# Down-projection weight staging: a third raw buffer with its own load semaphores, and an earlier start for the first down-projection splits

A Trainium2 kernel in raw Bass, reviewed for correctness before it was run.

## The reference

~~~python
import math
import jax, jax.numpy as jnp
from jax import lax
import numpy as np
D_MODEL = 1024
BATCH = 1
SEQ = 1024
DEPTH = 2
GLA_HEADS = 4
GLA_DV = D_MODEL // 8
GLA_DK = GLA_DV // 2
GLA_LOWRANK = 16
GLA_TAU = 16.0
GLA_CHUNK = 64
DIFF_HEADS = 4
DIFF_DV = D_MODEL // 8
DIFF_DQK = DIFF_DV // 2
Q_BLOCK = 128
REL_BUCKETS = 32
REL_MAX_DIST = 128
MIX_WIDTH = GLA_HEADS * GLA_DV + DIFF_HEADS * DIFF_DV
D_FF = -(-8 * D_MODEL // (3 * 256)) * 256
RMS_EPS = 1e-6
IN_SIZES = [
    GLA_HEADS * GLA_DK,
    GLA_HEADS * GLA_DK,
    GLA_HEADS * GLA_DV,
    GLA_HEADS * GLA_DV,
    GLA_LOWRANK,
    DIFF_HEADS * 2 * DIFF_DQK,
    DIFF_HEADS * 2 * DIFF_DQK,
    DIFF_HEADS * DIFF_DV,
]
IN_WIDTH = sum(IN_SIZES)
IN_SPLITS = [int(s) for s in np.cumsum(IN_SIZES)[:-1]]
kernel_name = "hymba_gla_diffattn_t5bias_sandwich_adaln"
def rms_norm(x, g):
    xf = x.astype(jnp.float32)
    y = xf * lax.rsqrt(jnp.mean(xf * xf, axis=-1, keepdims=True) + RMS_EPS)
    return (y * g.astype(jnp.float32)).astype(x.dtype)
def t5_bucket(rel):
    max_exact = REL_BUCKETS // 2
    n = jnp.maximum(rel, 0)
    nf = jnp.maximum(n, 1).astype(jnp.float32)
    large = max_exact + (jnp.log(nf / max_exact) / math.log(REL_MAX_DIST / max_exact)
                         * (REL_BUCKETS - max_exact)).astype(jnp.int32)
    large = jnp.minimum(large, REL_BUCKETS - 1)
    return jnp.where(n < max_exact, n, large)
def gla_chunked(q, k, v, log_a):
    B, S, H, dk = q.shape
    dv = v.shape[-1]
    C = GLA_CHUNK
    N = S // C
    def blk(t):
        return t.astype(jnp.float32).reshape(B, N, C, H, t.shape[-1]).transpose(0, 3, 1, 2, 4)
    q, k, v, log_a = blk(q) * (dk ** -0.5), blk(k), blk(v), blk(log_a)
    b = jnp.cumsum(log_a, axis=3)
    b_last = b[:, :, :, -1:, :]
    q_e = q * jnp.exp(b)
    k_e = k * jnp.exp(-b)
    causal = jnp.tril(jnp.ones((C, C), dtype=bool))
    a_intra = jnp.where(causal, jnp.einsum('bhncd,bhnjd->bhncj', q_e, k_e), 0.0)
    o_intra = jnp.einsum('bhncj,bhnjv->bhncv', a_intra, v)
    u = jnp.einsum('bhncd,bhncv->bhndv', k * jnp.exp(b_last - b), v)
    decay = jnp.exp(b_last[:, :, :, 0, :])
    def step(state, inp):
        u_n, d_n = inp
        return d_n[..., None] * state + u_n, state
    _, s_prev = lax.scan(step, jnp.zeros((B, H, dk, dv), jnp.float32),
                         (jnp.moveaxis(u, 2, 0), jnp.moveaxis(decay, 2, 0)))
    s_prev = jnp.moveaxis(s_prev, 0, 2)
    o = o_intra + jnp.einsum('bhncd,bhndv->bhncv', q_e, s_prev)
    return o.transpose(0, 2, 3, 1, 4).reshape(B, S, H, dv)
def diff_attention(q, k, v, rel_bias, lam):
    S = q.shape[1]
    scale = DIFF_DQK ** -0.5
    bias_tab = rel_bias.astype(jnp.float32)
    outs = []
    for i in range(S // Q_BLOCK):
        q0 = i * Q_BLOCK
        end = q0 + Q_BLOCK
        s = jnp.einsum('bqhmd,bkhmd->bhmqk', q[:, q0:end], k[:, :end]).astype(jnp.float32) * scale
        rel = jnp.arange(q0, end)[:, None] - jnp.arange(end)[None, :]
        bias = jnp.transpose(bias_tab[t5_bucket(rel)], (2, 0, 1))
        s = s + bias[None, :, None]
        s = jnp.where(rel >= 0, s, -jnp.inf)
        p = jax.nn.softmax(s, axis=-1)
        a = p[:, :, 0] - lam * p[:, :, 1]
        outs.append(jnp.einsum('bhqk,bkhv->bqhv', a.astype(v.dtype), v[:, :end]))
    return jnp.concatenate(outs, axis=1)
def token_mixer(h, w_in, w_gla_gate, b_gla_gate, gla_norm, diff_lambda, diff_norm,
                rel_bias, w_out, lam_init):
    B, S, _ = h.shape
    proj = h @ w_in
    gq, gk, gv, gr, ga, dq, dk, dv = jnp.split(proj, IN_SPLITS, axis=-1)
    log_a = jax.nn.log_sigmoid((ga @ w_gla_gate + b_gla_gate).astype(jnp.float32)) / GLA_TAU
    o_g = gla_chunked(gq.reshape(B, S, GLA_HEADS, GLA_DK), gk.reshape(B, S, GLA_HEADS, GLA_DK),
                      gv.reshape(B, S, GLA_HEADS, GLA_DV), log_a.reshape(B, S, GLA_HEADS, GLA_DK))
    o_g = rms_norm(o_g, gla_norm) * jax.nn.silu(gr.reshape(B, S, GLA_HEADS, GLA_DV).astype(jnp.float32))
    lf = diff_lambda.astype(jnp.float32)
    lam = jnp.exp(jnp.sum(lf[0] * lf[1])) - jnp.exp(jnp.sum(lf[2] * lf[3])) + lam_init
    o_d = diff_attention(dq.reshape(B, S, DIFF_HEADS, 2, DIFF_DQK), dk.reshape(B, S, DIFF_HEADS, 2, DIFF_DQK),
                         dv.reshape(B, S, DIFF_HEADS, DIFF_DV), rel_bias, lam)
    o_d = rms_norm(o_d.astype(jnp.float32), diff_norm) * (1.0 - lam_init)
    o = jnp.concatenate([o_g.reshape(B, S, -1), o_d.reshape(B, S, -1)], axis=-1).astype(h.dtype)
    return o @ w_out
def swiglu(h, w_gate_up, w_down):
    gate, up = jnp.split(h @ w_gate_up, 2, axis=-1)
    return (jax.nn.silu(gate) * up) @ w_down
def setup_inputs(seed: int = 0) -> dict:
    key = jax.random.key(seed)
    ks = jax.random.split(key, 16)
    f32 = jnp.float32
    nrm = lambda k, shape, s: jax.random.normal(k, shape, f32) * s
    return {
        "x": nrm(ks[0], (BATCH, SEQ, D_MODEL), 1.0),
        "c": nrm(ks[1], (BATCH, D_MODEL), 1.0),
        "w_mod": nrm(ks[2], (DEPTH, D_MODEL, 6 * D_MODEL), 0.5 * D_MODEL ** -0.5),
        "b_mod": nrm(ks[3], (DEPTH, 6 * D_MODEL), 0.02),
        "norm_gains": 1.0 + nrm(ks[4], (DEPTH, 4, D_MODEL), 0.05),
        "w_in": nrm(ks[5], (DEPTH, D_MODEL, IN_WIDTH), D_MODEL ** -0.5),
        "w_gla_gate": nrm(ks[6], (DEPTH, GLA_LOWRANK, GLA_HEADS * GLA_DK), GLA_LOWRANK ** -0.5),
        "b_gla_gate": nrm(ks[7], (DEPTH, GLA_HEADS * GLA_DK), 0.1),
        "gla_norm": 1.0 + nrm(ks[8], (DEPTH, GLA_DV), 0.05),
        "diff_lambda": nrm(ks[9], (DEPTH, 4, DIFF_DQK), 0.1),
        "diff_norm": 1.0 + nrm(ks[10], (DEPTH, DIFF_DV), 0.05),
        "rel_bias": nrm(ks[11], (REL_BUCKETS, DIFF_HEADS), 0.5),
        "w_out": nrm(ks[12], (DEPTH, MIX_WIDTH, D_MODEL), MIX_WIDTH ** -0.5),
        "w_gate_up": nrm(ks[13], (DEPTH, D_MODEL, 2 * D_FF), D_MODEL ** -0.5),
        "w_down": nrm(ks[14], (DEPTH, D_FF, D_MODEL), D_FF ** -0.5),
    }
def reference(x, c, w_mod, b_mod, norm_gains, w_in, w_gla_gate, b_gla_gate, gla_norm,
              diff_lambda, diff_norm, rel_bias, w_out, w_gate_up, w_down):
    cond = jax.nn.silu(c)
    for l in range(DEPTH):
        lam_init = 0.8 - 0.6 * math.exp(-0.3 * l)
        mod = (cond @ w_mod[l] + b_mod[l])[:, None, :]
        sh1, sc1, g1, sh2, sc2, g2 = jnp.split(mod, 6, axis=-1)
        h = rms_norm(x, norm_gains[l, 0]) * (1.0 + sc1) + sh1
        y = token_mixer(h, w_in[l], w_gla_gate[l], b_gla_gate[l], gla_norm[l], diff_lambda[l],
                        diff_norm[l], rel_bias, w_out[l], lam_init)
        x = x + g1 * rms_norm(y, norm_gains[l, 1])
        h = rms_norm(x, norm_gains[l, 2]) * (1.0 + sc2) + sh2
        y = swiglu(h, w_gate_up[l], w_down[l])
        x = x + g2 * rms_norm(y, norm_gains[l, 3])
    return x
_drawn_inputs = setup_inputs
def setup_inputs(seed=0):
    import zlib
    import numpy as np
    out = dict(_drawn_inputs(seed))
    spreads = {}
    factors = {'b_gla_gate': 3.736, 'gla_norm': 4.142, 'diff_lambda': 4.811, 'diff_norm': 3.144}
    for name, (base, spread) in spreads.items():
        noise = np.random.default_rng([zlib.crc32(name.encode()), seed]).standard_normal(out[name].shape)
        drawn = base * np.exp(spread * noise) if base else spread * noise
        out[name] = __import__('jax').numpy.asarray(drawn.astype(out[name].dtype))
    for name, factor in factors.items():
        out[name] = (out[name] * factor).astype(out[name].dtype)
    return out
~~~

## The kernel before

This version passed the check below.

Parts that the change does not touch are left out, as marked.

~~~python
import math
import numpy as np
import concourse.bass as bass
from concourse import mybir
from contextlib import ExitStack
F32 = mybir.dt.float32
F32R = mybir.dt.float32r
ACT = mybir.ActivationFunctionType
ALU = mybir.AluOpType
AX = mybir.AxisListType
D = 1024
S = 1024
L = 2
P = 128
KT = D // P
NT = S // P
HALF = 512
LOW = 16
DK = 64
DV = 128
CH = 64
HEADS = 4
FF = -(-8 * D // (3 * 256)) * 256
JT = FF // P
W_IN = 3088
C_GQ, C_GK, C_GV, C_GR, C_GA, C_DQ, C_DV = 0, 256, 512, 1024, 1536, 1552, 2576
EPS = 1e-6
BUCKETS, MAX_DIST = 32, 128
MASKED = -3.0e38
NEAR = 2 * P
N_GA, N_GK0, N_WG, N_GK1, N_GQ0, N_GQ1 = range(6)
N_GV = 6
N_GR = N_GV + 4
N_DQK = N_GR + 4
N_DV = N_DQK + 8
N_OUT = N_DV + 4
N_FF = N_OUT + KT
N_DOWN = N_FF + 2 * JT
GROUPS = ((0, 1, 2), (3, 4, 5), (6, 7))
DSTEPS = len(GROUPS) * JT
SLOTS = N_DOWN + DSTEPS
MODS = 6 * KT
SLOT = KT * P
assert SLOTS % 2 == 0
P_A, P_B, P_G = 0, 8, 16
P_GN, P_DN, P_LAM, P_BG, NPAR = 48, 49, 50, 51, 53
R_BM, R_GAIN, R_REST, NKEPT = 0, MODS, MODS + 4 * KT, MODS + 4 * KT + 5
MOD1 = 2 * KT
MOD2 = MODS - MOD1
CHUNKS = MOD1 + MOD2
MRING = 4
Y_PAIR = ((0, 1, 2, 3, 0, 1, 0, 1), (0, 1, 2, 3, 0, 1, 2, 3))
T_PAIR = ((2, 2, 2, 0, 1, 0, 2, 3), (2, 2, 3, 2, 3, 2, 3, 2))
T_AFTER = ((2, 2, 2, 4, 5, 4, 6, 7), (2, 2, 3, 2, 3, 2, 3, 2))
VK = 4
C_ID, C_MASK, C_LAM = 0, P, 2 * P
NCONST = 2 * P + 2 * L
NROW = 2 * (KT * 4) + 2 * L
def layer_constants():
# ... lines 60 to 80 left out
def build(nc, x, c, w_mod, b_mod, gains, w_in, w_gate, b_gate, gla_norm, lam_w, diff_norm,
          rel_bias, w_out, w_gu, w_down, consts, onehot, skew, gates, out):
    ctx = ExitStack()
    with ctx:
# ... lines 85 to 93 left out
        def sem(name):
            return ctx.enter_context(nc.semaphore(name))
# ... lines 96 to 98 left out
        F = sb("F", [P, JT * S])
        W = sb("W", [P, 5 * 1024])
# ... lines 101 to 112 left out
        ps = ctx.enter_context(nc.psum_tensor("ps", [P, 8, 512], F32))
# ... lines 114 to 124 left out
               [W[:, 4096:5120].rearrange("p (a n) -> p a n", a=8), acts[:, 0:8, 2 * P:3 * P]]]
        xn = [[F[:, 12288:13312], F[:, 13312:14336]], [block4(0), block4(4)]]
        vt = [[F[:, 14336:15360], F[:, 15360:16384]], [block4(8), block4(12)]]
        junk = [F[:, 20480:21504], block4(16)]
        def col_tile(tile, c, k):
            if c:
                return tile[:, k // 2, k % 2 * P:k % 2 * P + P]
            return tile[:, k * P:k * P + P]
        def as_k(tile, c):
            return tile.rearrange("p a (b n) -> p a b n", n=P) if c else tile.rearrange(
                "p (a b n) -> p a b n", b=2, n=P)
        def wres(k, z):
            return wo_a[:, k, z, :] if k < 6 else wo_b[:, k - 6, z, :]
        def wdown(s, z):
            if s % 4 < 2:
                return wsp[:, s % 4, z, :].rearrange("p (a n) -> p a n", n=2 * P)
            k = 4 * (s % 4 - 2)
            return hT[:, z, k:k + 4, 6 * P:8 * P]
        def aslot(g, k, z):
            w = P * len(GROUPS[g])
            at = (2 * (k % 2) + z) * 3 * P if g < 2 else (2 * (k % 4) + z) * 2 * P
            return asp[:, at:at + w]
        Wd = W[:, 0:256]
        We = [W[:, 256 + 256 * i:512 + 256 * i] for i in range(3)]
        Wqe = [[W[:, 1024 + 512 * r + 256 * z:1280 + 512 * r + 256 * z] for z in range(2)]
               for r in range(2)]
        Wke, Wkd, Wkn = W[:, 2048:2304], W[:, 2304:2560], W[:, 2560:2816]
        Wvt = W[:, 2816:3328]
        Wam = W[:, 3584:4096]
        Wsq = Wam
        Ws = [W[:, 4096 + 256 * i:4352 + 256 * i] for i in range(4)]
        Wq, Wj = [W[:, 0:1024], W[:, 4096:5120]], W[:, 3072:3200]
        Wf = [W[:, 3200 + 32 * z:3232 + 32 * z] for z in range(6)]
# ... lines 158 to 160 left out
        own_sum = [F[:, P * q:P * q + P] for q in range(MOD2)]
        next_ring = [F[:, (JT - 2 + z) * S:(JT - 1 + z) * S] for z in range(2)]
        next_sums = W[:, 3072:3072 + MOD1 * P]
        next_acc = [W[:, 3072 + SLOT * z:3072 + SLOT * z + SLOT] for z in range(MOD1 // KT)]
        rows_in, lam_in = F[:, 21504:21760], F[:, 21760:22272]
        bias_rows = W[:, 0:HEADS * 3 * P]
        cols, lam_prod = W[:, 1536:1792], W[:, 1792:2048]
        hot, hot_bias, rel = W[:, 2048:2432], W[:, 4480:4992], W[:, 4992:4992 + HEADS]
        mod_first = ([F[:, 8192 + 2048 * z:10240 + 2048 * z] for z in range(6)]
                     + [W[:, 2432:4480], raw.rearrange("p r n -> p (r n)")])
        S_SS, S_MS, S_RS = 0, 24, 48
        S_GSS, S_GMS, S_GRS = 72, 76, 80
        A_NM, A_R, A_RI, A_CO = 0, 16, 32, 48
        s_cst, s_small, s_ones, s_mh = sem("s_cst"), sem("s_small"), sem("s_ones"), sem("s_mh")
        s_raw = [sem("s_raw0"), sem("s_raw1")]
        s_hi, s_lo = sem("s_hi"), sem("s_lo")
        s_pe = sem("s_pe")
        s_rows, s_cols, s_cond = sem("s_rows"), sem("s_cols"), sem("s_cond")
        s_mf = [sem(f"s_mf{k}") for k in range(KT)]
        s_mfd = sem("s_mfd")
        s_mo = [sem(f"s_mo{r}") for r in range(MRING)]
        s_mn = [sem(f"s_mn{r}") for r in range(2)]
        s_ma = sem("s_ma")
        s_mod, s_modv, s_par = sem("s_mod"), sem("s_modv"), sem("s_par")
        s_lp, s_lr, s_le = sem("s_lp"), sem("s_lr"), sem("s_le")
        s_rx, s_rb, s_rbs, s_skew = sem("s_rx"), sem("s_rb"), sem("s_rbs"), sem("s_skew")
        s_cur = sem("s_cur")
        s_bias = sem("s_bias")
        s_xl = [sem(f"s_xl{i}") for i in range(4)]
        s_xr = [sem("s_xr0"), sem("s_xr1"), sem("s_xr2")]
        s_n1ss, s_n1ms, s_n1rs = sem("s_n1ss"), sem("s_n1ms"), sem("s_n1rs")
# ... lines 192 to 208 left out
        s_gO, s_gsq, s_gss, s_gms = sem("s_gO"), sem("s_gsq"), sem("s_gss"), sem("s_gms")
        s_grs, s_gG, s_gvt = sem("s_grs"), sem("s_gG"), sem("s_gvt")
        s_oT, s_ov = sem("s_oT"), sem("s_ov")
        s_oh, s_ol = sem("s_oh"), sem("s_ol")
        s_qz, s_fin = sem("s_qz"), sem("s_fin")
        s_q, s_qk, s_ba, s_mx = sem("s_q"), sem("s_qk"), sem("s_ba"), sem("s_mx")
        s_ex, s_rc, s_co, s_ad = sem("s_ex"), sem("s_rc"), sem("s_co"), sem("s_ad")
        s_at, s_ate, s_pv = sem("s_at"), sem("s_ate"), sem("s_pv")
        s_asq, s_ams, s_ars, s_on = sem("s_asq"), sem("s_ams"), sem("s_ars"), sem("s_on")
        s_gt, s_gb = sem("s_gt"), sem("s_gb")
        s_f1, s_f2 = sem("s_f1"), sem("s_f2")
        s_ah, s_al = sem("s_ah"), sem("s_al")
        block = ctx.enter_context(nc.Block())
        CREDIT = 2
        def raw_in(l, n):
            return l * (8 * SLOTS) + 16 * (n // 2 + 1)
        def kn(a):
            return a.rearrange("p (k n) -> p k n", k=KT)
        def tile_of_pairs(base, i, r):
            return F[:, base:base + 2 * S].rearrange("p (a n) -> p a n", a=2)[
                :, :, bass.ds(i * (2 * P) + r * P, P)]
        def head_of_hT(m, h):
            return hT[:, m].rearrange("p k s -> p (k s)")[:, bass.ds(h * S, S)]
        def own_share(m):
            if not 4 <= m < 16:
                return range(0)
            at = (0, 3, 6)[(m - 4) % 3] + (m - 4) // 3 * 8
            return range(at, at + (3, 3, 2)[(m - 4) % 3])
        def uses(l, c, t):
            return 16 * ((2 * l + c) * (3, 3, 2)[t % 3] + t // 3)
        def uses_after(l, c, q):
# ... lines 240 to 244 left out
        def wait_y(eng, l, c, t):
            if c == 0 and t == 2:
                eng.wait_ge(s_pe, l * SLOTS + N_OUT + KT + CREDIT)
            elif c == 0:
                eng.wait_ge(s_y, l * 12 + (t + 1 if t < 2 else t))
            elif t in (2, 5, 7):
                eng.wait_ge(s_pe, l * SLOTS + N_DOWN + JT * (t // 3 + 1) + CREDIT)
            else:
                eng.wait_ge(s_y, l * 12 + 7 + t - t // 3 + 1)
# ... lines 254 to 257 left out
        xv = out.rearrange("(t p) d -> p t d", p=P)
        def apart(eng):
            eng.nop(nofuse=True)
        @block.sync
        def _(sp):
            sp.dma_start(cst[:], consts).then_inc(s_cst, 16)
            at = 0
            for src in (gains.rearrange("l i (k p) -> (l i k) p", p=P), gla_norm, diff_norm,
                        b_gate.rearrange("l (k p) -> (l k) p", p=P),
                        c.rearrange("b (k p) -> (b k) p", p=P)):
                n = src.shape[0]
                sp.dma_start(rows_in[at:at + n, 0:P], src).then_inc(s_small, 16)
                at += n
            sp.dma_start(rows_in[0:L * MODS, P:2 * P],
                         b_mod.rearrange("l (k p) -> (l k) p", p=P)).then_inc(s_small, 16)
            sp.dma_start(lam_in,
                         lam_w.rearrange("l i d -> (l i d)")[None, :].to_broadcast([P, L * 4 * DK])
                         ).then_inc(s_small, 16)
            sp.dma_start(rel[0:BUCKETS], rel_bias).then_inc(s_small, 16)
            sp.dma_start(hot[0:BUCKETS + 1], onehot).then_inc(s_small, 16)
            mods = w_mod.rearrange("l (k p) c -> p l k c", p=P)
            for k in range(KT):
                sp.dma_start(mod_first[k], mods[:, 0, k, 0:MOD1 * P]).then_inc(s_mf[k], 16)
            sp.wait_ge(s_rbs, HEADS)
            sp.dma_start(skew.rearrange("h q j -> q h j"),
                         bias_rows.rearrange("p (h j) -> p h j", h=HEADS)
# ... lines 284 to 287 left out
            wdn = w_down.rearrange("l (k p) c -> p l k c", p=P)
            sp.wait_ge(s_mfd, 1)
            for l in range(0, L):
                def load(g, r, dst, src):
                    sp.wait_ge(s_lo, g + 1)
                    apart(sp)
                    sp.dma_start(dst, src).then_inc(s_raw[r], 16)
                def columns(n, c0, w=P):
                    r = n % 2
# ... lines 297 to 299 left out
                def own_mods(share):
                    for q in share:
                        if q >= MRING:
                            sp.wait_ge(s_mod, l * CHUNKS + q - MRING + 1)
                        c0 = MOD1 * P + q // KT * SLOT
                        sp.dma_start(own_ring[q % MRING], mods[:, l, q % KT, c0:c0 + SLOT]
# ... lines 306 to 312 left out
                if l == 0:
                    sp.wait_ge(s_xn, 8)
                else:
                    sp.wait_ge(s_hl, l * 16 + 8)
                own_mods(range(MRING))
                columns(N_GQ0, C_GQ)
# ... lines 319 to 337 left out
                    load(l * SLOTS + n, n % 2, raw[:, n % 2, :], wo[:, l, k, :])
                for j in range(JT):
                    for r in range(2):
                        n = N_FF + 2 * j + r
                        c0 = j * P + r * FF
                        load(l * SLOTS + n, r, kn(raw[:, r, :]), wgu[:, l, :, c0:c0 + P])
                    if l + 1 < L and j < MOD1:
                        if j < 2:
                            sp.wait_ge(s_xss, yj(l, 0, 7) + 1)
                        else:
                            sp.wait_ge(s_mod, l * CHUNKS + MOD2 + j - 1)
                        c0 = j // KT * SLOT
                        sp.dma_start(next_ring[j % 2], mods[:, l + 1, j % KT, c0:c0 + SLOT]
                                     ).then_inc(s_mn[j % 2], 16)
                for s in range(DSTEPS):
                    n = N_DOWN + s
                    load(l * SLOTS + n, n % 2, raw[:, n % 2, :], wdn[:, l, s % JT, :])
        @block.gpsimd
        def _(pool):
            def load_x(src, pairs):
                for i in pairs:
                    apart(pool)
                    pool.dma_start(F[:, 2048 * i:2048 * i + 2048].rearrange("p (t d) -> p t d", t=2),
                                   src[:, 2 * i:2 * i + 2, :]).then_inc(s_xl[i], 16)
            xi = x.rearrange("(t p) d -> p t d", p=P)
            load_x(xi, range(4))
            nc.gpsimd.memset(mhalf[:], -0.5).then_inc(s_mh, 1)
            pool.wait_ge(s_mh, 1)
            pool.wait_ge(s_cond, 1)
            def rsqrt(into, frm, w, done):
                nc.gpsimd.tensor_tensor(st[:, into:into + w], st[:, frm:frm + w],
                                        mhalf[:, 0:w], ALU.pow).then_inc(done, 1)
# ... lines 370 to 388 left out
            for l in range(0, L):
# ... lines 390 to 434 left out
                gate_row(l, 1)
                pool.wait_ge(s_f2, l * JT + JT + CREDIT)
                for q in range(2):
                    pool.wait_ge(s_st[q], uses_after(l, 0, q))
# ... lines 439 to 462 left out
        def _(act):
            def hi(l, n, np_=P, w=SLOT):
                r = n % 2
                act.wait_ge(s_raw[r], raw_in(l, n))
                act.wait_ge(s_pe, l * SLOTS + n + 1)
                nc.scalar.activation(wsp[0:np_, r, 0, 0:w], raw[0:np_, r, 0:w],
                                     ACT.Copy).then_inc(s_hi, 1)
            def hi_dyn(l, n0, i):
                r = n0 % 2
                act.wait_ge(s_raw[r], l * (8 * SLOTS) + i * 16 + 16 * (n0 // 2 + 1))
                act.wait_ge(s_pe, l * SLOTS + i * 2 + (n0 + 1))
                nc.scalar.activation(wsp[:, r, 0, :], raw[:, r, :], ACT.Copy).then_inc(s_hi, 1)
            def hi_ff(l, i, q):
                n0 = N_FF + q + 2
                r = n0 % 2
                act.wait_ge(s_raw[r], l * (8 * SLOTS) + i * 32 + 16 * (n0 // 2 + 1))
                act.wait_ge(s_pe, l * SLOTS + i * 4 + (n0 + 1))
                nc.scalar.activation(wsp[:, r, 0, :], raw[:, r, :], ACT.Copy).then_inc(s_hi, 1)
            def pair(r):
                return ps[:, 2 * r:2 * r + 2, :].rearrange("p a b -> p (a b)")
            act.wait_ge(s_cols, 1)
            nc.scalar.activation(cond[:], cols[:, 72:80], ACT.Silu).then_inc(s_cond, 1)
            act.wait_ge(s_lr, 1)
            nc.scalar.activation(ast[:, 4:8], ast[:, 0:4], ACT.Exp).then_inc(s_le, 1)
            for l in range(0, L):
# ... lines 488 to 512 left out
                def norm_hi(c, t):
# ... lines 514 to 520 left out
                    else:
                        src = kn(vt[c][t % 2])
                    nc.scalar.activation(to, src, ACT.Copy).then_inc(s_hh, 1)
                def as_junk(c, a):
                    return a.rearrange("p (a n) -> p a n", a=4) if c else a
# ... lines 526 to 537 left out
                def hT_hi(c0, t):
# ... lines 539 to 553 left out
                    nc.scalar.activation(hT[:, 0, :, t * P:t * P + P],
                                         F[:, Fv4 + D * (t % 4):Fv4 + D * (t % 4) + D]
                                         .rearrange("p (k n) -> p k n", k=KT),
                                         ACT.Copy).then_inc(s_hh, 1)
                for t in range(NT if l == 0 else 0):
                    hT_hi(0, t)
                act.wait_ge(s_pe, l * SLOTS + 1 + CREDIT)
                hi(l, N_WG, LOW, 256)
                nc.scalar.activation(gaT[:, 0, :], pair(0)[0:LOW], ACT.Copy).then_inc(s_gah, 1)
                for n, dst in ((N_GK0, Fgk), (N_WG, None), (N_GK1, Fgk + S), (N_GQ0, Fgq),
                               (N_GQ1, Fgq + S)):
                    act.wait_ge(s_pe, l * SLOTS + n + 1 + CREDIT)
                    hi(l, n + 2)
                    if dst is not None:
                        b = {N_GK0: 1, N_GK1: 0, N_GQ0: 1, N_GQ1: 0}[n]
                        nc.scalar.activation(F[:, dst:dst + S], pair(b), ACT.Copy).then_inc(s_tev, 1)
                for q in range(3 if l else 0):
                    act.wait_ge(s_st[q], uses_after(l - 1, 1, q))
# ... lines 572 to 583 left out
                for t in range(NT):
                    if t < NT - 1:
                        act.wait_ge(s_nt, l * 21 + 7 + t + 1)
                    else:
                        act.wait_ge(s_pe, l * SLOTS + N_GR + 4 + CREDIT)
                    nc.scalar.activation(F[:, Fg + 512 * t:Fg + 512 * t + 512], ps[:, t, :],
                                         ACT.Silu).then_inc(s_gr, 1)
                def gla_exps(i, r, at):
                    act.wait_ge(s_gD, at + 1)
                    C = tile_of_pairs(Flg, i, r)
# ... lines 594 to 598 left out
                def gla_tile(i, r, at, more):
                    act.wait_ge(s_gd, at + 1)
                    nc.scalar.activation(Wvt, F[:, bass.ds(i * 1024 + (Fv + r * 512), 512)],
                                         ACT.Copy).then_inc(s_gvt, 1)
                    hi_dyn(l, N_DQK + r + 2, i)
                    nc.scalar.activation(F[:, bass.ds(i * (2 * S) + (Fq + r * S), S)], pair(r),
                                         ACT.Copy).then_inc(s_tev, 1)
                    if more is not None:
                        gla_exps(*more, at + 1)
# ... lines 608 to 645 left out
                def hi_out(k):
                    n = N_OUT + k
                    act.wait_ge(s_raw[n % 2], raw_in(l, n))
                    if k < 2:
                        act.wait_ge(s_q, l * HEADS + HEADS)
# ... lines 651 to 654 left out
                    else:
                        act.wait_ge(s_at, 1 + l * 48 + 48)
                    nc.scalar.activation(wres(k, 0), raw[:, n % 2, :], ACT.Copy).then_inc(s_hi, 1)
                def head(h, more):
                    u0, b0, g0 = counts(h)
                    def probs(b, g):
# ... lines 661 to 664 left out
                        nc.scalar.activation(F[:, Fat + 512 * g:Fat + 512 * g + w], ps[:, 6, 0:w],
                                             ACT.Copy).then_inc(s_ate, 1)
                    def outs(b):
                        act.wait_ge(s_pv, 1 + b0 + b + 1)
# ... lines 669 to 672 left out
                        nc.scalar.activation(F[:, bass.ds(h * S + (Fg + b * DV), DV)],
                                             ps[:, 7, 0:DV], ACT.Copy).then_inc(s_on, 1)
                    for b in range(NT):
                        probs(b, 0)
# ... lines 677 to 732 left out
                x_square(0, 5, s_yss, y0(5) + 1)
                hi(l, N_FF)
                hi(l, N_FF + 1)
                y_square(0, 6, s_xss, y0(5) + 1)
                norm_va(0, 5)
                norm_hi(0, 5)
                x_square(0, 6, s_yss, y0(6) + 1)
                y_square(0, 7, s_xss, y0(6) + 1)
                norm_va(0, 6)
                norm_hi(0, 6)
                x_square(0, 7, s_yss, y0(7) + 1)
                norm_va(0, 7)
                norm_hi(0, 7)
                for q in range(2):
                    act.wait_ge(s_st[q], uses_after(l, 0, q))
                for i in range(0, JT // 2):
                    for jj in range(2):
                        act.wait_ge(s_pe, l * SLOTS + i * 4 + (N_FF + 2 * jj + 1 + CREDIT))
                        if i * 4 + 2 * jj + 2 < 2 * JT:
                            hi_ff(l, i, 2 * jj)
                        act.wait_ge(s_f2, l * JT + i * 2 + (jj + 1))
                        nc.scalar.activation(W[:, 1024 + 1024 * jj:2048 + 1024 * jj],
                                             pair(2 * jj), ACT.Silu).then_inc(s_f1, 1)
                        if i * 4 + 2 * jj + 2 < 2 * JT:
                            hi_ff(l, i, 2 * jj + 1)
                def hi_down(s):
                    n = N_DOWN + s
                    act.wait_ge(s_raw[n % 2], raw_in(l, n))
                    before = s - 2 if s < 2 else -1 if s < 4 else s - 4
                    act.wait_ge(s_pe, down_step(l, before) + 1 + CREDIT)
                    nc.scalar.activation(wdown(s, 0), raw_4(s), ACT.Copy).then_inc(s_hi, 1)
                def raw_4(s):
                    a = raw[:, s % 2, :]
                    return a.rearrange("p (a n) -> p a n", n=2 * P)
                def hi_act(s):
                    g, k = s // JT, s % JT
                    act.wait_ge(s_f2, l * JT + k + 1 + CREDIT)
                    if s >= 2:
                        before = s - 4 if g == 2 and k >= 4 else s - 2
                        act.wait_ge(s_pe, down_step(l, before) + 1 + CREDIT)
                    c0 = P * GROUPS[g][0]
                    nc.scalar.activation(aslot(g, k, 0), acts[:, k, c0:c0 + P * len(GROUPS[g])],
                                         ACT.Copy).then_inc(s_ah, 1)
                def feed(s):
                    if s + 2 < DSTEPS:
                        hi_act(s + 2)
                    if s + 4 < DSTEPS:
                        hi_down(s + 4)
                    elif l + 1 < L and s + 4 >= DSTEPS + 2:
                        n = s + 2 - DSTEPS
                        hi(l + 1, n, P, KT * LOW if n == 0 else SLOT)
                def y1(t):
                    return yj(l, 1, t)
                hi_act(0)
                hi_act(1)
                for s in range(4):
                    hi_down(s)
                for g in range(3):
                    b = 3 * g
                    for k in range(JT):
                        feed(g * JT + k)
                        if l + 1 < L and g:
                            t = b - 3
                            if k == 1:
                                x_square(1, t, s_yss, y1(t + 2) + 1)
                            if k == 2:
                                x_square(1, t + 1, s_xss, y1(t) + 1)
                            if k == 4:
                                x_square(1, t + 2, s_xss, y1(t + 1) + 1)
                            if k in (8, 12, 16):
                                norm_va(1, t + (k - 8) // 4)
# ... lines 804 to 824 left out
        def _(dve):
            v = nc.vector
            def pair(r):
                return ps[:, 2 * r:2 * r + 2, :].rearrange("p a b -> p (a b)")
            def lo(l, n, np_=P, w=SLOT):
                r = n % 2
                dve.wait_ge(s_hi, l * SLOTS + n + 1)
                v.tensor_tensor(wsp[0:np_, r, 1, 0:w], raw[0:np_, r, 0:w],
                                wsp[0:np_, r, 0, 0:w].bitcast(F32), ALU.subtract).then_inc(s_lo, 1)
            def lo_dyn(l, n0, i):
                r = n0 % 2
                dve.wait_ge(s_hi, l * SLOTS + i * 2 + (n0 + 1))
                v.tensor_tensor(wsp[:, r, 1, :], raw[:, r, :], wsp[:, r, 0, :].bitcast(F32),
                                ALU.subtract).then_inc(s_lo, 1)
            def lo_ff(l, i, q):
                n0 = N_FF + q + 2
                r = n0 % 2
                dve.wait_ge(s_hi, l * SLOTS + i * 4 + (n0 + 1))
                v.tensor_tensor(wsp[:, r, 1, :], raw[:, r, :], wsp[:, r, 0, :].bitcast(F32),
                                ALU.subtract).then_inc(s_lo, 1)
            dve.sem_inc(s_lo, CREDIT)
            dve.sem_inc(s_pe, CREDIT)
# ... lines 847 to 899 left out
            for l in range(0, L):
# ... lines 901 to 922 left out
                def hT_lo(c0, t):
                    dve.wait_ge(s_hh, l * 16 + c0 + t + 1)
                    v.tensor_tensor(hT[:, 1, :, t * P:t * P + P],
                                    kn(F[:, Fv4 + D * (t % 4):Fv4 + D * (t % 4) + D]),
                                    hT[:, 0, :, t * P:t * P + P].bitcast(F32),
                                    ALU.subtract).then_inc(s_hl, 1)
                def norm_out(c0):
                    for t in range(NT + 1):
# ... lines 931 to 949 left out
                v.tensor_tensor(gaT[:, 1, :], pair(0)[0:LOW], gaT[:, 0, :].bitcast(F32),
                                ALU.subtract).then_inc(s_gal, 1)
                lo_sums(N_GK0 + 2)
                lo_sums(N_WG + 2)
# ... lines 954 to 962 left out
                v.scalar_tensor_tensor(F[:, Flg:Flg + 2048], F[:, Flg:Flg + 2048], 0.0,
                                       W[:, 0:2048], ALU.min, ALU.subtract).then_inc(s_lg, 1)
                for n in range(N_GV, N_GV + 4):
                    lo_sums(n + 2)
                for t in range(NT):
                    if t < NT - 1:
                        dve.wait_ge(s_nt, l * 21 + t + 1)
                    else:
                        dve.wait_ge(s_pe, l * SLOTS + N_GV + 4 + CREDIT)
                    v.tensor_copy(F[:, Fv + 512 * t:Fv + 512 * t + 512], ps[:, t, :]
                                  ).then_inc(s_gv, 1)
# ... lines 974 to 1093 left out
                def lo_out(k):
                    n = N_OUT + k
                    dve.wait_ge(s_hi, l * SLOTS + n + 1)
                    v.tensor_tensor(wres(k, 1), raw[:, n % 2, :], wres(k, 0).bitcast(F32),
                                    ALU.subtract).then_inc(s_lo, 1)
                def head(h, more):
                    u0 = l * 64 + h * 16
# ... lines 1101 to 1204 left out
                def norm_lo(c, t):
# ... lines 1206 to 1211 left out
                    else:
                        src = kn(vt[c][t % 2])
                    v.tensor_tensor(to, src, top, ALU.subtract).then_inc(s_hl, 1)
                dve.wait_ge(s_gb, l * 32 + 16)
                y_mean(0, 0)
# ... lines 1217 to 1262 left out
                y_sum(0, 6)
                x_mean(0, 6)
                y_mean(0, 7)
                x_scale(0, 6)
                y_mul(0, 7)
                norm_v(0, 6)
                y_sum(0, 7)
                norm_lo(0, 6)
                x_mean(0, 7)
                x_scale(0, 7)
                norm_v(0, 7)
                norm_lo(0, 7)
                dve.wait_ge(s_st[2], uses_after(l, 0, 2))
                def lo_down(s):
                    dve.wait_ge(s_hi, down_step(l, s) + 1)
                    v.tensor_tensor(wdown(s, 1), raw[:, s % 2, :].rearrange("p (a n) -> p a n", n=2 * P),
                                    wdown(s, 0).bitcast(F32), ALU.subtract).then_inc(s_lo, 1)
                def lo_act(s):
                    g, k = s // JT, s % JT
                    c0 = P * GROUPS[g][0]
                    dve.wait_ge(s_ah, l * DSTEPS + s + 1)
                    v.tensor_tensor(aslot(g, k, 1), acts[:, k, c0:c0 + P * len(GROUPS[g])],
                                    aslot(g, k, 0).bitcast(F32), ALU.subtract).then_inc(s_al, 1)
                for j in range(JT):
                    if j + 1 < JT:
                        lo(l, N_FF + 2 * j + 2)
                        lo(l, N_FF + 2 * j + 3)
                    else:
                        lo_act(0)
                        lo_act(1)
                        lo_down(0)
                    dve.wait_ge(s_f1, l * JT + j + 1)
                    dve.wait_ge(s_pe, l * SLOTS + N_FF + 2 * j + 2 + CREDIT)
                    v.tensor_tensor(F[:, j * 1024:j * 1024 + 1024],
                                    W[:, 1024 + 1024 * (j % 2):2048 + 1024 * (j % 2)],
                                    pair(2 * (j % 2) + 1), ALU.mult).then_inc(s_f2, 1)
                    if l + 1 < L and j < MOD1:
                        dve.wait_ge(s_mn[j % 2], 16 * (j // 2 + 1))
# ... lines 1301 to 1364 left out
        def _(pe):
            mm = nc.tensor.matmul
            def pair(r):
                return ps[:, 2 * r:2 * r + 2, :].rearrange("p a b -> p (a b)")
            def three(o, a, b, start, stop):
# ... lines 1370 to 1392 left out
            for l in range(0, L):
                def split(n):
                    pe.wait_ge(s_lo, l * SLOTS + n + 1 + CREDIT)
                def norm_tr(t):
                    pe.wait_ge(s_xn, t + 1)
# ... lines 1398 to 1441 left out
                pe.wait_ge(s_hl, j + 8)
                columns(0, 0, (1,), w=LOW, m=LOW).then_inc(s_pe, 1)
                columns(1, 1, (1,)).then_inc(s_pe, 1)
                split(N_WG)
                pe.wait_ge(s_gal, l + 1)
                for i in range(4):
                    p, hf = i // 2, i % 2
                    last = three(ps[:, 4 + i, :], lambda z: wsp[0:LOW, 0, z, p * P:p * P + P],
                                 lambda z: gaT[:, z, hf * HALF:hf * HALF + HALF], True, True)
                last.then_inc(s_pe, 1)
                split(N_GK1)
                columns(1, 0).then_inc(s_pe, 1)
                split(N_GQ0)
                pe.wait_ge(s_tev, l * 12 + 1)
                columns(0, 1).then_inc(s_pe, 1)
                split(N_GQ1)
                pe.wait_ge(s_tev, l * 12 + 2)
                columns(1, 0).then_inc(s_pe, 1)
                def rows(n0, free):
                    for i in range(4):
                        n = n0 + i
                        split(n)
                        for t in range(NT):
# ... lines 1465 to 1471 left out
                            if i == 3 and t < NT - 1:
                                last.then_inc(s_nt, 1)
                        last.then_inc(s_pe, 1)
                def free_gv(t):
                    pe.wait_ge(s_tev, l * 12 + 4)
# ... lines 1477 to 1485 left out
                for i in range(0, NT // 2):
                    for r in range(2):
# ... lines 1488 to 1500 left out
                        last.then_inc(s_gA, 1)
                        columns(r, r, (1,)).then_inc(s_pe, 1)
                        pe.wait_ge(s_gd, at + 1)
                        pe.wait_ge(s_gvt, at + 1)
# ... lines 1505 to 1623 left out
                for k in range(KT):
# ... lines 1625 to 1627 left out
                    for t in GROUPS[0]:
                        last = out_tile(t, (k,))
                        if k == KT - 1 and t < 2:
                            last.then_inc(s_y, 1)
                    last.then_inc(s_pe, 1)
                    if 1 <= k <= 4:
                        to_features_d(k - 1)
# ... lines 1635 to 1660 left out
                pe.wait_ge(s_hl, j + 8)
                columns(0, 0, (1,)).then_inc(s_pe, 1)
                columns(1, 1, (1,)).then_inc(s_pe, 1)
                for i in range(1, JT):
                    pe.wait_ge(s_f2, l * JT + i + 1)
                    for r in range(2):
                        split(N_FF + 2 * i + r)
                        columns(r, 2 * (i % 2) + r).then_inc(s_pe, 1)
                for s in range(DSTEPS):
                    g, k = s // JT, s % JT
                    split(N_DOWN + s)
                    pe.wait_ge(s_al, 1 + l * DSTEPS + s + 1)
                    for t in GROUPS[g]:
                        if k == 0:
                            if t < 2:
                                pe.wait_ge(s_f2, l * JT + JT - 1 + CREDIT)
                            elif t < 4:
                                pe.wait_ge(s_f2, l * JT + JT + CREDIT)
                                if t == 3 and l + 1 < L:
                                    pe.wait_ge(s_modv, l * 2 + 3)
                            elif t == 6 and l + 1 < L:
                                pe.wait_ge(s_v, nj(l, 1, 2) + 1)
                                pe.wait_ge(s_va, nj(l, 1, 2) + 1)
                            elif t == 6:
                                pe.wait_ge(s_yu, 1 + yj(l, 1, 2) + 1)
                            else:
                                pe.wait_ge(s_yu, 1 + yj(l, 1, {4: 0, 5: 1, 7: 3}[t]) + 1)
                        i = t - GROUPS[g][0]
                        last = y_mms(1, t, lambda z, k: aslot(g, k, z)[:, i * P:i * P + P],
                                     lambda zz, k, h: wdown(s, zz)[:, 2 * h:2 * h + 2, :]
                                     if s % 4 >= 2 else wsp[:, s % 4, zz, 512 * h:512 * h + 512],
                                     (k,), JT - 1)
                        if k == JT - 1 and t not in (2, 5, 7):
                            last.then_inc(s_y, 1)
                    last.then_inc(s_pe, 1)
                    if l + 1 < L:
                        if s == 8:
                            pe.wait_ge(s_f2, l * JT + JT + CREDIT)
                            pe.wait_ge(s_mod, l * CHUNKS + CHUNKS)
                            for q in range(MOD1):
                                last = mm(ps[:, 7, q:q + 1], next_sums[:, q * P:q * P + P],
                                          ones[:, 0:1], start=True, stop=True)
                            last.then_inc(s_ma, 1)
                        if g and k in (6, 10, 14):
                            turn(1, 3 * g - 3 + (k - 6) // 4)
_INS = ["x", "c", "w_mod", "b_mod", "norm_gains", "w_in", "w_gla_gate", "b_gla_gate", "gla_norm",
        "diff_lambda", "diff_norm", "rel_bias", "w_out", "w_gate_up", "w_down"]
def kernel(**inputs):
# ... lines 1709 to 1714 left out
    for name, a in given:
# ... lines 1716 to 1718 left out
        args.append(nc.dram_tensor(f"in_{name}", a.shape, F32, kind="ExternalInput").ap())
    args.append(nc.dram_tensor("bias_rows", (HEADS, P, 3 * P), F32, kind="Internal").ap())
    args.append(nc.dram_tensor("gates", (L, 2, KT, P), F32, kind="Internal").ap())
    out = nc.dram_tensor("out_x", (S, D), F32, kind="ExternalOutput").ap()
# ... lines 1723 to 1727 left out
~~~

## The change

The down-projection streams `w_down` rows through two fp32 staging buffers before each is split into high and low parts. From step 24 on, the change adds a third buffer in activation columns that the first output group no longer needs, so weight loads run further ahead. Down-projection loads get three semaphores `s_rd`, one per buffer, and `s_raw` is left to the other weight slots. ScalarE also prepares the first two activation splits and the first down weight before the last SiLU, so VectorE does not wait there.

~~~diff
--- before.py
+++ after.py
@@ -40,9 +40,12 @@
 DSTEPS = len(GROUPS) * JT
 SLOTS = N_DOWN + DSTEPS
 MODS = 6 * KT
 SLOT = KT * P
-assert SLOTS % 2 == 0
+assert SLOTS % 2 == 0 and N_DOWN % 2 == 0
+def raw_of(s):
+    return s % 2 if s < JT else (s - JT) % 3
+RAW_USES = [sum(raw_of(s) == r for s in range(DSTEPS)) for r in range(3)]
 P_A, P_B, P_G = 0, 8, 16
 P_GN, P_DN, P_LAM, P_BG, NPAR = 48, 49, 50, 51, 53
 R_BM, R_GAIN, R_REST, NKEPT = 0, MODS, MODS + 4 * KT, MODS + 4 * KT + 5
 MOD1 = 2 * KT
@@ -136,11 +139,11 @@
         def wres(k, z):
             return wo_a[:, k, z, :] if k < 6 else wo_b[:, k - 6, z, :]
         def wdown(s, z):
             if s % 4 < 2:
-                return wsp[:, s % 4, z, :].rearrange("p (a n) -> p a n", n=2 * P)
+                return wsp[:, s % 4, z, :].rearrange("p (a b n) -> p a b n", a=4, b=2)
             k = 4 * (s % 4 - 2)
-            return hT[:, z, k:k + 4, 6 * P:8 * P]
+            return hT[:, z, k:k + 4, 6 * P:8 * P].rearrange("p a (b n) -> p a b n", b=2)
         def aslot(g, k, z):
             w = P * len(GROUPS[g])
             at = (2 * (k % 2) + z) * 3 * P if g < 2 else (2 * (k % 4) + z) * 2 * P
             return asp[:, at:at + w]
@@ -172,8 +175,9 @@
         S_GSS, S_GMS, S_GRS = 72, 76, 80
         A_NM, A_R, A_RI, A_CO = 0, 16, 32, 48
         s_cst, s_small, s_ones, s_mh = sem("s_cst"), sem("s_small"), sem("s_ones"), sem("s_mh")
         s_raw = [sem("s_raw0"), sem("s_raw1")]
+        s_rd = [sem("s_rd0"), sem("s_rd1"), sem("s_rd2")]
         s_hi, s_lo = sem("s_hi"), sem("s_lo")
         s_pe = sem("s_pe")
         s_rows, s_cols, s_cond = sem("s_rows"), sem("s_cols"), sem("s_cond")
         s_mf = [sem(f"s_mf{k}") for k in range(KT)]
@@ -220,9 +224,17 @@
         s_ah, s_al = sem("s_ah"), sem("s_al")
         block = ctx.enter_context(nc.Block())
         CREDIT = 2
         def raw_in(l, n):
-            return l * (8 * SLOTS) + 16 * (n // 2 + 1)
+            return l * (8 * N_DOWN) + 16 * (n // 2 + 1)
+        def down_in(l, s):
+            r = raw_of(s)
+            return 16 * (l * RAW_USES[r] + sum(raw_of(q) == r for q in range(s + 1)))
+        def raw_down(s, a, b):
+            r = raw_of(s)
+            if r == 2:
+                return acts[:, 8:16, 2 * P:3 * P].rearrange("p (a b) n -> p a b n", a=a)
+            return raw[:, r, :].rearrange("p (a b n) -> p a b n", a=a, b=b)
         def kn(a):
             return a.rearrange("p (k n) -> p k n", k=KT)
         def tile_of_pairs(base, i, r):
             return F[:, base:base + 2 * S].rearrange("p (a n) -> p a n", a=2)[
@@ -349,10 +361,14 @@
                         c0 = j // KT * SLOT
                         sp.dma_start(next_ring[j % 2], mods[:, l + 1, j % KT, c0:c0 + SLOT]
                                      ).then_inc(s_mn[j % 2], 16)
                 for s in range(DSTEPS):
-                    n = N_DOWN + s
-                    load(l * SLOTS + n, n % 2, raw[:, n % 2, :], wdn[:, l, s % JT, :])
+                    sp.wait_ge(s_lo, l * SLOTS + N_DOWN + s + (1 if s < JT + 2 else 0))
+                    apart(sp)
+                    sp.dma_start(raw_down(s, 4, 2) if raw_of(s) == 2 else raw[:, raw_of(s), :],
+                                 wdn[:, l, s % JT, :].rearrange("p (a b n) -> p a b n", a=4, b=2)
+                                 if raw_of(s) == 2 else wdn[:, l, s % JT, :]
+                                 ).then_inc(s_rd[raw_of(s)], 16)
         @block.gpsimd
         def _(pool):
             def load_x(src, pairs):
                 for i in pairs:
@@ -744,27 +760,13 @@
                 norm_va(0, 7)
                 norm_hi(0, 7)
                 for q in range(2):
                     act.wait_ge(s_st[q], uses_after(l, 0, q))
-                for i in range(0, JT // 2):
-                    for jj in range(2):
-                        act.wait_ge(s_pe, l * SLOTS + i * 4 + (N_FF + 2 * jj + 1 + CREDIT))
-                        if i * 4 + 2 * jj + 2 < 2 * JT:
-                            hi_ff(l, i, 2 * jj)
-                        act.wait_ge(s_f2, l * JT + i * 2 + (jj + 1))
-                        nc.scalar.activation(W[:, 1024 + 1024 * jj:2048 + 1024 * jj],
-                                             pair(2 * jj), ACT.Silu).then_inc(s_f1, 1)
-                        if i * 4 + 2 * jj + 2 < 2 * JT:
-                            hi_ff(l, i, 2 * jj + 1)
                 def hi_down(s):
-                    n = N_DOWN + s
-                    act.wait_ge(s_raw[n % 2], raw_in(l, n))
+                    act.wait_ge(s_rd[raw_of(s)], down_in(l, s))
                     before = s - 2 if s < 2 else -1 if s < 4 else s - 4
                     act.wait_ge(s_pe, down_step(l, before) + 1 + CREDIT)
-                    nc.scalar.activation(wdown(s, 0), raw_4(s), ACT.Copy).then_inc(s_hi, 1)
-                def raw_4(s):
-                    a = raw[:, s % 2, :]
-                    return a.rearrange("p (a n) -> p a n", n=2 * P)
+                    nc.scalar.activation(wdown(s, 0), raw_down(s, 4, 2), ACT.Copy).then_inc(s_hi, 1)
                 def hi_act(s):
                     g, k = s // JT, s % JT
                     act.wait_ge(s_f2, l * JT + k + 1 + CREDIT)
                     if s >= 2:
@@ -772,8 +774,23 @@
                         act.wait_ge(s_pe, down_step(l, before) + 1 + CREDIT)
                     c0 = P * GROUPS[g][0]
                     nc.scalar.activation(aslot(g, k, 0), acts[:, k, c0:c0 + P * len(GROUPS[g])],
                                          ACT.Copy).then_inc(s_ah, 1)
+                for i in range(0, JT // 2):
+                    for jj in range(2):
+                        if i * 2 + jj < JT - 1:
+                            act.wait_ge(s_pe, l * SLOTS + i * 4 + (N_FF + 2 * jj + 1 + CREDIT))
+                        if i * 4 + 2 * jj + 2 < 2 * JT:
+                            hi_ff(l, i, 2 * jj)
+                        if i * 2 + jj == JT - 1:
+                            hi_act(0)
+                            hi_act(1)
+                            hi_down(0)
+                        act.wait_ge(s_f2, l * JT + i * 2 + (jj + 1))
+                        nc.scalar.activation(W[:, 1024 + 1024 * jj:2048 + 1024 * jj],
+                                             pair(2 * jj), ACT.Silu).then_inc(s_f1, 1)
+                        if i * 4 + 2 * jj + 2 < 2 * JT:
+                            hi_ff(l, i, 2 * jj + 1)
                 def feed(s):
                     if s + 2 < DSTEPS:
                         hi_act(s + 2)
                     if s + 4 < DSTEPS:
@@ -782,11 +799,9 @@
                         n = s + 2 - DSTEPS
                         hi(l + 1, n, P, KT * LOW if n == 0 else SLOT)
                 def y1(t):
                     return yj(l, 1, t)
-                hi_act(0)
-                hi_act(1)
-                for s in range(4):
+                for s in range(1, 4):
                     hi_down(s)
                 for g in range(3):
                     b = 3 * g
                     for k in range(JT):
@@ -1274,10 +1289,9 @@
                 norm_lo(0, 7)
                 dve.wait_ge(s_st[2], uses_after(l, 0, 2))
                 def lo_down(s):
                     dve.wait_ge(s_hi, down_step(l, s) + 1)
-                    v.tensor_tensor(wdown(s, 1), raw[:, s % 2, :].rearrange("p (a n) -> p a n", n=2 * P),
-                                    wdown(s, 0).bitcast(F32), ALU.subtract).then_inc(s_lo, 1)
+                    v.tensor_tensor(wdown(s, 1), raw_down(s, 4, 2), wdown(s, 0).bitcast(F32), ALU.subtract).then_inc(s_lo, 1)
                 def lo_act(s):
                     g, k = s // JT, s % JT
                     c0 = P * GROUPS[g][0]
                     dve.wait_ge(s_ah, l * DSTEPS + s + 1)
@@ -1686,9 +1700,10 @@
                             else:
                                 pe.wait_ge(s_yu, 1 + yj(l, 1, {4: 0, 5: 1, 7: 3}[t]) + 1)
                         i = t - GROUPS[g][0]
                         last = y_mms(1, t, lambda z, k: aslot(g, k, z)[:, i * P:i * P + P],
-                                     lambda zz, k, h: wdown(s, zz)[:, 2 * h:2 * h + 2, :]
+                                     lambda zz, k, h: hT[:, zz, 4 * (s % 4 - 2) + 2 * h:
+                                                         4 * (s % 4 - 2) + 2 * h + 2, 6 * P:8 * P]
                                      if s % 4 >= 2 else wsp[:, s % 4, zz, 512 * h:512 * h + 512],
                                      (k,), JT - 1)
                         if k == JT - 1 and t not in (2, 5, 7):
                             last.then_inc(s_y, 1)
~~~

## The check

The check is the build for the chip, then a run in the instruction-level simulator with its race detector on. The run must end, and the outputs must be finite and agree with the reference within bounds. The ways it can end:

A. it passes
B. a data race: two accesses to the same memory (SBUF, PSUM or DRAM) that nothing orders, a PSUM bank conflict among them
C. a semaphore race: a wait that different increments can meet, or an increment or clear that is not ordered with a wait and can change what the wait sees
D. deadlock or hang: instructions wait on each other for ever, whether the build finds the cycle, the simulator stops, or the run times out
E. NaN or inf turns up in an output or on the way
F. wrong values: finite, but they differ from the reference by more than the check allows
G. a read of memory that was never written or still holds another tile's data, or an access out of bounds
H. the build refuses the kernel: no space, an operand or instruction that the hardware rules do not allow, or a check of the builder such as low-precision accumulation
I. the chip stops the program with an error

## The review, before the run

Constants: `JT`=22, `N_FF`=34, `N_DOWN`=78, `DSTEPS`=66, `SLOTS`=144. `RAW_USES` is [26, 26, 14], which sums to 66.

**Semaphore counts (highest risk).** Before the change all 144 slots per layer incremented `s_raw`, 72 per parity, or 1152 = `8 * SLOTS`. Now the down loads go to `s_rd`. Only slots 0..77 increment `s_raw`: 39 per parity, 624 per layer, 1248 over both layers.

`raw_in` follows, with `l * (8 * N_DOWN)`. `hi_dyn` and `hi_ff` do not call `raw_in`. They carry their own copy of the formula, and no hunk touches them:
- `act.wait_ge(s_raw[r], l * (8 * SLOTS) + i * 16 + 16 * (n0 // 2 + 1))`
- `act.wait_ge(s_raw[r], l * (8 * SLOTS) + i * 32 + 16 * (n0 // 2 + 1))`

In layer 0 both are right, since the base is 0. In layer 1 the first `hi_dyn` is `hi_dyn(l, N_DQK + r + 2, i)` with r=0, i=0, so n0=16. It waits for `s_raw[0]` >= 1152 + 16*9 = 1296.

When slot 16 has landed the semaphore stands at 624 + 144 = 768. Even if every load of the program ran it would end at 1248, so the wait can never be met.

The loads cannot run on anyway. Slot 18 needs `s_lo` from slot 16, `lo_dyn` needs `s_hi` from this same blocked `hi_dyn`, and TensorE's `split` needs `s_lo`. SP, VectorE and TensorE all stop behind ScalarE in layer 1's GLA section. `hi_ff` would fail the same way later: its first layer-1 wait is 1152 + 16*19 = 1456.

**`s_rd` counts.** `down_in` counts uses per buffer plus `l * RAW_USES[r]`, which matches the increments. One load is in flight per buffer. Safe.

**Buffer reuse.** `s_lo` starts with a credit of 2.
- For s < 24 the wait `N_DOWN + s + 1` means `lo_down(s-2)` is done, the two-buffer rule.
- For s >= 24 the wait `N_DOWN + s` means `lo_down(s-3)` is done. `raw_of(25)`=0 follows `raw_of(22)`=0, so this fits.
- At the seam, s=22 and s=23 follow s=20 and s=21. Safe.
- At the layer end, raw[0] was last used by s=64 and raw[1] by s=65. Layer 1's slots 0 and 1 wait for exactly those.

**Third buffer, `acts[:, 8:16, 2*P:3*P]`.** It is first written by the load for s=24, after `lo_down(21)`. `hi_down(21)` waited for TensorE step 17, which waited on `s_al` past `lo_act(17)`. So the last group-0 reads of k=8..15 are ordered before the load. The visible aliases used during the down-projection use columns 0:256, or k=0..7 in these columns. A few alias definitions are not shown, which leaves a small race risk.

**Earlier ScalarE work at j=21.** The dropped `s_pe` wait is 40 + 39 = 79. `hi_down(0)` waits for `down_step(l, -2) + 1 + CREDIT` = 79 before the SiLU, so the gate matmul is still ordered. VectorE's `lo_act(0)`, `lo_act(1)`, `lo_down(0)` come before its wait on `s_f1`, in matching order. `hi_act(0)` and `hi_act(1)` need only early `s_f2` values. The last SiLU needs j=19's product, which VectorE finishes earlier. No cycle in layer 0.

**Shapes.** ScalarE and VectorE operands are [128, 4, 2, 128] on both sides. Partitions stay in dim 0, as the Trainium skill's SBUF page requires. TensorE's `hT` slice is the same [128, 2, 256] as before. The DMA views agree in shape. Dtypes are unchanged.

**Numerics and uninitialised reads.** The split arithmetic is the same. Each `s_rd` wait covers the whole load before the read.

Least trust: the unchanged layer bases in `hi_dyn` and `hi_ff`. They agree with the new increments only when l=0.

Chances: A 2%, B 3%, C 1%, D 90%, E 0.5%, F 1%, G 0.5%, H 2%, I 0%.

Forecast: D.

## The result

The version deadlocked.

~~~text
DeadlockException: Deadlock detected!
simulate(): machine quiescent with 54 timeline(s) still parked — deadlock:
  core 0 I-1299: parked on SemWait { wait: SyncWait { sync_type: semaphore, id: 196, ant_name: Some("s_gms"), wait_mode: sem_ge_imm, wait_value: Some(9), wait_reg: None }, receive_overhead_ns: 35 }
  core 0 I-1301: parked on DeviceAcquire { device: Engine { engine: Pool, component: WAIT_STAGE }, role: OTHER, parts: DeviceParts { mask: 65535, mode: 0 } }
  core 0 I-1303: parked on DeviceAcquire { device: Engine { engine: Pool, component: WAIT_STAGE }, role: OTHER, parts: DeviceParts { mask: 65535, mode: 0 } }
  core 0 I-1305: parked on DeviceAcquire { device: Engine { engine: Pool, component: WAIT_STAGE }, role: OTHER, parts: DeviceParts { mask: 65535, mode: 0 } }
  core 0 I-1307: parked on DeviceAcquire { device: Engine { engine: Pool, component: WAIT_STAGE }, role: OTHER, parts: DeviceParts { mask: 65535, mode: 0 } }
  core 0 I-1309: parked on DeviceAcquire { device: Engine { engine: Pool, component: WAIT_STAGE }, role: OTHER, parts: DeviceParts { mask: 65535, mode: 0 } }
  core 0 I-1311: parked on DeviceAcquire { device: Engine { engine: Pool, component: WAIT_STAGE }, role: OTHER, parts: DeviceParts { mask: 65535, mode: 0 } }
  core 0 I-1313: parked on DeviceAcquire { device: Engine { engine: Pool, component: WAIT_STAGE }, role: OTHER, parts: DeviceParts { mask: 65535, mode: 0 } }
  core 0 I-1315: parked on DeviceAcquire { device: Engine { engine: Pool, component: WAIT_STAGE }, role: OTHER, parts: DeviceParts { mask: 65535, mode: 0 } }
  core 0 I-15306: parked on DeviceAcquire { device: Engine { engine: PE, component: WAIT_STAGE }, role: OTHER, parts: DeviceParts { mask: 65535, mode: 0 } }
  core 0 I-15306: parked on SemWait { wait: SyncWait { sync_type: semaphore, id: 192, ant_name: Some("s_gS"), wait_mode: sem_ge_imm, wait_value: Some(17), wait_reg: None }, receive_overhead_ns: 29 }
  core 0 I-15307: parked on DeviceAcquire { device: Engine { engine: PE, component: WAIT_STAGE }, role: OTHER, parts: DeviceParts { mask: 65535, mode: 0 } }
  core 0 I-15308: parked on DeviceAcquire { device: Engine { engine: PE, component: WAIT_STAGE }, role: OTHER, parts: DeviceParts { mask: 65535, mode: 0 } }
  core 0 I-15309: parked on DeviceAcquire { device: Engine { engine: PE, component: WAIT_STAGE }, role: OTHER, parts: DeviceParts { mask: 65535, mode: 0 } }
  core 0 I-15310: parked on DeviceAcquire { device: Engine { engine: PE, component: WAIT_STAGE }, role: OTHER, parts: DeviceParts { mask: 65535, mode: 0 } }
[cut]
~~~

## The repair

A later version passed the same check. Against the failing version:

~~~diff
--- before.py
+++ after.py
@@ -479,25 +479,25 @@
         def _(act):
             def hi(l, n, np_=P, w=SLOT):
                 r = n % 2
                 act.wait_ge(s_raw[r], raw_in(l, n))
                 act.wait_ge(s_pe, l * SLOTS + n + 1)
                 nc.scalar.activation(wsp[0:np_, r, 0, 0:w], raw[0:np_, r, 0:w],
                                      ACT.Copy).then_inc(s_hi, 1)
             def hi_dyn(l, n0, i):
                 r = n0 % 2
-                act.wait_ge(s_raw[r], l * (8 * SLOTS) + i * 16 + 16 * (n0 // 2 + 1))
+                act.wait_ge(s_raw[r], l * (8 * N_DOWN) + i * 16 + 16 * (n0 // 2 + 1))
                 act.wait_ge(s_pe, l * SLOTS + i * 2 + (n0 + 1))
                 nc.scalar.activation(wsp[:, r, 0, :], raw[:, r, :], ACT.Copy).then_inc(s_hi, 1)
             def hi_ff(l, i, q):
                 n0 = N_FF + q + 2
                 r = n0 % 2
-                act.wait_ge(s_raw[r], l * (8 * SLOTS) + i * 32 + 16 * (n0 // 2 + 1))
+                act.wait_ge(s_raw[r], l * (8 * N_DOWN) + i * 32 + 16 * (n0 // 2 + 1))
                 act.wait_ge(s_pe, l * SLOTS + i * 4 + (n0 + 1))
                 nc.scalar.activation(wsp[:, r, 0, :], raw[:, r, :], ACT.Copy).then_inc(s_hi, 1)
             def pair(r):
                 return ps[:, 2 * r:2 * r + 2, :].rearrange("p a b -> p (a b)")
             act.wait_ge(s_cols, 1)
             nc.scalar.activation(cond[:], cols[:, 72:80], ACT.Silu).then_inc(s_cond, 1)
             act.wait_ge(s_lr, 1)
             nc.scalar.activation(ast[:, 4:8], ast[:, 0:4], ACT.Exp).then_inc(s_le, 1)
             for l in range(0, L):
~~~

## Which parts matter

Each of these was run through the same check:

- only the part of the repair at lines 488 to 488 (from `act.wait_ge(s_raw[r], l * (8 * SLOTS) + i * 16 + 16 * (n0 // 2 + 1))`) of the failing version: deadlocked, as before
- only the part of the repair at lines 494 to 494 (from `act.wait_ge(s_raw[r], l * (8 * SLOTS) + i * 32 + 16 * (n0 // 2 + 1))`) of the failing version: deadlocked, as before

## Why

**The fault.** `s_raw[r]` is a running count that is never reset between layers, so every layer-1 wait needs a base equal to what layer 0 added. Before the change, all 144 slots of a layer incremented `s_raw`: 72 per parity, 16 each, or 1152 = `8 * SLOTS`. The change sends the 66 down-projection loads to `s_rd`. Layer 0 now adds only 39 × 16 = 624 = `8 * N_DOWN` per parity.

`raw_in` was moved to `l * (8 * N_DOWN)`. Two helpers do not call `raw_in` and kept the old base:
- `hi_dyn`: `act.wait_ge(s_raw[r], l * (8 * SLOTS) + i * 16 + 16 * (n0 // 2 + 1))`
- `hi_ff`: `act.wait_ge(s_raw[r], l * (8 * SLOTS) + i * 32 + 16 * (n0 // 2 + 1))`

With l=0 both are right.

**Order of events.** In layer 1's `gla_tile`, ScalarE makes the `Wvt` copy and then calls `hi_dyn(l, N_DQK + r + 2, i)`. For r=0, i=0 this is slot 16, and it waits for `s_raw[0]` >= 1152 + 144 = 1296.

On SP, slot 16's load comes first and brings the count to 624 + 144 = 768. The next load into the same buffer, slot 18, stands after `sp.wait_ge(s_lo, g + 1)`. With the credit of 2, that wait needs slot 16's `lo`. That `lo` waits for `s_hi`, whose increment is on the activation behind ScalarE's stuck wait (a wait on `s_pe` stands between them). So ScalarE waits for loads that SP cannot issue before ScalarE goes on.

No order of events could help: both layers together raise `s_raw[0]` only to 1248.

**The message.** The printed part shows Pool parked on `s_gms` >= 9 and TensorE on `s_gS` >= 17. The GLA section has 8 tiles per layer, so these values would suit the first tile of layer 1 if the two semaphores rise by one and by two per tile. Their increments are not in the lines shown. The parked `s_raw` wait itself is not in the printed part of the message.

**The repair.** Both lines take the base `l * (8 * N_DOWN)`. The slot-16 wait becomes 768, which is the count once that load has landed and before the next load into that buffer can start. The wait therefore still protects the read. This cures the fault: the waits again name the load they need, and the repaired version passed the whole check.

Both lines are needed, and the runs decide it. With only `hi_dyn` repaired the kernel still deadlocked. By count, `hi_ff` then asks for 1152 + 304 = 1456 in layer 1 where 928 is right. With only `hi_ff` repaired it deadlocked too, since `hi_dyn` comes earlier. The messages of these two runs are not printed, so where each stopped rests on the arithmetic.

**What has nothing to do with it.** The repair leaves these untouched: the third staging buffer, `raw_of`, `down_in`, the reduced `s_lo` wait, the earlier `hi_act` and `hi_down(0)`, and the four-dimensional views. The repaired version passed with all of them in place.

## On a chip

It would hang on a chip too: the wait asks for more than all the program's increments of that semaphore add up to, and the code shown holds no other way past it. The Trainium skill's "Debugging Trainium Hangs" page lists unsatisfiable semaphore waits among the usual causes of kernel hangs; the failing version was not run on a chip.

## The review in hindsight

The review was right in both cause and letter. The deciding step was to compare the new count of increments with every wait on `s_raw`, not only with the helper the change had edited: "`hi_dyn` and `hi_ff` do not call `raw_in`. They carry their own copy of the formula, and no hunk touches them".

It then put in numbers, 1296 asked against 768 available. It closed the case with the program-wide total, 1248, which rules out that later loads could meet the wait.

It also said that `hi_ff` would fail on its own. The run with only the `hi_dyn` line repaired, which still deadlocked, agrees with that.

The places it called safe, among them the `s_rd` counts, the reuse at the seam of steps 22 to 24 and the earlier ScalarE work, were left unchanged by the repair, and that version passed. The small race risk it kept for the third buffer, on account of aliases not shown, did not come true in that run.

## What to carry to other kernels

When a change moves some increments of a running semaphore to another one, list every wait on the old semaphore and recompute its per-trip base, including waits that spell the formula out by hand. Put in numbers for the second trip of the outer loop, because a wrong base multiplied by `l` does not show in the first. Compare each wait with the total of all increments of its semaphore in the program: if the semaphore starts at zero, a wait above that total can never be met. Repair all copies together; here, mending either one alone still deadlocked.
